# A change to a kernel

A Trainium2 kernel in raw Bass. Each change is traced through the code before it is run; then its result is given, and at the end why.

## The inputs

From the reference program:

~~~python
D_MODEL = 1024
BATCH = 1
SEQ = 256
DEPTH = 1
MIX_WIDTH = D_MODEL
SGU_GROUPS = 4
SGU_CH = D_MODEL // 8
SGU_WIDTH = SGU_GROUPS * SGU_CH
CHUNK = 128
DIFF_HEADS = 4
DIFF_QK_DIM = D_MODEL // 16
DIFF_V_DIM = 2 * DIFF_QK_DIM
DIFF_QK_WIDTH = DIFF_HEADS * 2 * DIFF_QK_DIM
DIFF_WIDTH = DIFF_HEADS * DIFF_V_DIM
Q_BLOCK = 128
IN_WIDTH = 2 * SGU_WIDTH + 2 * DIFF_QK_WIDTH + DIFF_WIDTH
MEM_LEN = 256
MEM_HEADS = 4
MEM_HEAD_DIM = D_MODEL // MEM_HEADS
MEM_WIDTH = MEM_HEADS * MEM_HEAD_DIM
N_GROUPS = 4
EXPERTS_PER_GROUP = 8
N_EXPERTS = N_GROUPS * EXPERTS_PER_GROUP
TOP_K = 2
D_EXPERT = D_MODEL // 2
EXPERT_BLOCK = 128
RMS_EPS = 1e-6
LN_EPS = 1e-5
DEPTH_2 = 2
N_A_LAYERS = (DEPTH_2 + 1) // 2
N_B_LAYERS = DEPTH_2 - N_A_LAYERS
HEAD_DIM = 64
MEM_WIDTH_2 = MEM_HEADS * HEAD_DIM
PRIMARY_WIDTH = D_MODEL - MEM_WIDTH_2
B_HEADS = PRIMARY_WIDTH // HEAD_DIM
CONV_CH = PRIMARY_WIDTH
CONV_WIDTH = 31
D_FF = 256 * ((8 * D_MODEL // 3 + 255) // 256)
MOBA_BLOCK = 256
def setup_inputs(seed=0):
    out = dict(first_inputs(seed))
    for name, value in second_inputs(seed + 1).items():
        if name != "x":
            out[name + "_2"] = value
    return out
def setup_inputs(seed=0):
    import zlib
    import numpy as np
    out = dict(_drawn_inputs(seed))
    spreads = {}
    factors = {'sgu_ln_b': 4.055,
     'lambda_k1': 4.47,
     'lambda_q2': 4.519,
     'norm_xq': 2.751,
     'norm_mem': 3.775,
     'b_router_group': 18.62,
     'b_router_expert': 7.278,
     'ffn1_norm_g_2': 8.0,
     'mix_norm_g_2': 8.0,
     'mem_norm_g_2': 8.0,
     'mem_q_norm_g_2': 8.0,
     'mem_k_norm_g_2': 8.0,
     'ffn2_norm_g_2': 8.0,
     'a_dw_bias_2': 33.752,
     'a_ln_g_2': 64.0,
     'a_ln_b_2': 64.0,
     'kv_norm_g_2': 36.081,
     'k_norm_g_2': 33.023,
     'b_q_norm_g_2': 40.185}
    for name, (base, spread) in spreads.items():
        noise = np.random.default_rng([zlib.crc32(name.encode()), seed]).standard_normal(out[name].shape)
        drawn = base * np.exp(spread * noise) if base else spread * noise
        out[name] = __import__('jax').numpy.asarray(drawn.astype(out[name].dtype))
    for name, factor in factors.items():
        out[name] = (out[name] * factor).astype(out[name].dtype)
    return out
~~~

## The kernel

This version passes the check below. Parts that the changes do not touch are left out, as marked.

~~~python
from contextlib import ExitStack
import concourse.bass as bass
import numpy as np
from concourse import mybir
P = 128
F32 = mybir.dt.float32
F32R = mybir.dt.float32r
BF16 = mybir.dt.bfloat16
I32 = mybir.dt.int32
U32 = mybir.dt.uint32
ALU = mybir.AluOpType
ACT = mybir.ActivationFunctionType
AX = mybir.AxisListType.X
TOK = 256
TT = TOK // P
D = 1024
KT = D // P
CW = 256
RAW = 6
SPLIT = 3
CH = KT * CW
D_FF = 2816
PAIRS = D_FF // CW
FT = D_FF // P
EXPERTS, GROUPS, D_EXPERT = 32, 4, 512
SLOTS = 32
EG = 4
MAX_ROUNDS = TOK // SLOTS
RMS_EPS, LN_EPS = 1e-6, 1e-5
# ... lines 30 to 34 left out
C_ID, C_ONES, C_BLK, C_ROT, C_LT, C_TRIL, C_ND, C_CAUSAL, C_SLOT, C_GRP, C_THR, C_FREQ, C_END = (
# ... lines 36 to 60 left out
G_MIX, G_XQ, G_MEM, G_FFN1, G_MIX2, G_MEM2, G_FFN2, G_KV, G_LNG, G_LNB, G_DWB, G_SGUB, G_A = (
    0, 8, 16, 24, 40, 56, 72, 88, 96, 102, 108, 114, 118)
CONV_TAPS, CONV_TILES = 31, 6
TAP_GROUPS = [(j, 4) for j in range(0, CONV_TAPS, 4)]
PE_TAPS = 12
TAP_GROUPS += [(j, 2) for j in range(0, PE_TAPS, 4)]
DW_ROWS = CONV_TAPS * CONV_TILES
G_DW, G_HEAD = 128, 128 + DW_ROWS
G_END = G_HEAD + 6
HG_MQ, HG_MK, HG_K, HG_Q = 0, 2, 4, 5
def weight_plan(w):
    plan = []
    def cols(name, layer, n, start=0):
        a = w[name][layer] if layer is not None else w[name]
        plan.extend((a, start + CW * i, "cols") for i in range(n))
# ... lines 76 to 89 left out
    for i in range(3):
        cols("a_w_in_2", 0, 1, CW * i)
        cols("a_w_in_2", 0, 1, CW * (3 + i))
    cols("a_w_in_2", 0, 1, CW * 6)
# ... lines 94 to 104 stand in the diff
    return plan, starts
def build(nc, ins, consts, out):
# ... lines 107 to 110 left out
    ffn_starts = [starts[f"ffn{i}"] for i in range(4)]
    in_ffn = {c for s in ffn_starts for c in range(s, s + 3 * PAIRS)}
    with ExitStack() as ctx:
        def sb(name, shape, dt=F32):
            return ctx.enter_context(nc.sbuf_tensor(name, shape, dt))
        def sem(name):
            return ctx.enter_context(nc.semaphore(name))
        ps = [ctx.enter_context(nc.psum_tensor(f"bank{i}", [P, 512], F32)) for i in range(8)]
# ... lines 119 to 139 left out
        prob_t = sb("prob_t", [P, 2, 512])
        cst = sb("cst", [P, C_END])
        cols = sb("cols", [P, G_END])
# ... lines 143 to 147 left out
        zeros = sb("zeros", [P, 512], BF16)
        picks = sb("picks", [P, 2, 2, 8], U32)
        extra_i = sb("extra_i", [P, 1], I32)
        ident = cst[:, C_ID:C_ID + P]
        ones = cst[:, C_ONES:C_ONES + P]
        blk64 = cst[:, C_BLK:C_BLK + P]
        rot = cst[:, C_ROT:C_ROT + P]
        before = cst[:, C_LT:C_LT + P]
        slot_row = cst[:, C_SLOT:C_SLOT + SLOTS]
        def area(at, *shape):
            n = int(np.prod(shape))
            v = arena[:, at:at + n]
            if len(shape) == 1:
                return v
            return v.rearrange("p (a b) -> p a b", a=shape[0])
# ... lines 163 to 182 left out
        kb_t, vb_a = area(6144, 6, TOK), area(7680, 2, 768)
        cos_t, sin_t = area(9216, TOK), area(9472, TOK)
        PADW = CONV_TAPS - 1 + TOK
        conv_in, conv_out = area(4096, 6, PADW), area(1024, 6, TOK)
        sig = area(2560, 2, TOK)
        diag = area(6144, 16, P)
        conv_sq = xn[:, :, :].rearrange("p t d -> p (t d)")[:, 0:CONV_TILES * TOK].rearrange("p (a b) -> p a b", a=CONV_TILES)
# ... lines 190 to 195 stand in the diff
            return small[:, at[0] - n:at[0]]
        sumsq, meansq, root, rstd = take(2), take(2), take(2), take(2)
        nmax, psum_e, rsum = take(8), take(8), take(8)
        oss, oms, ort, ors = take(8), take(8), take(8), take(8)
        bn6, bn2 = take(48), take(16)
# ... lines 201 to 210 left out
        kss, kms, krt, krs = take(16), take(16), take(16), take(16)
# ... lines 212 to 224 left out
        hi_ready, lo_ready = sem("hi_ready"), sem("lo_ready")
        chunk_used = sem("chunk_used")
        evac_a, evac_v = sem("evac_a"), sem("evac_v")
        ss_ready, ms_ready, rt_ready, xn_ready = [sem(n) for n in ("ss_ready", "ms_ready", "rt_ready", "xn_ready")]
        tr_done, xhi_ready, xlo_ready = sem("tr_done"), sem("xhi_ready"), sem("xlo_ready")
        s_full, nm_ready, e_ready, p_ready, t_done, pt_ready, o_done, o_hi, o_evac = [sem(n) for n in (
            "s_full", "nm_ready", "e_ready", "p_ready", "t_done", "pt_ready", "o_done", "o_hi", "o_evac")]
        sq_ready, hs_done, hms_ready, hrt_ready, hn_ready, rot_done = [sem(n) for n in (
# ... lines 233 to 240 stand in the diff
        outer_half = sem("outer_half")
        in_m2w = [sem(f"in_m2w{i}") for i in range(2)]
        in_m2r, m2_piece = sem("in_m2r"), sem("m2_piece")
        m2_turned, m2_x, m2_kv, m2_evac, m2_ms, m2_root, m2_rows, m2_back, m2_k = [sem(n) for n in (
            "m2_turned", "m2_x", "m2_kv", "m2_evac", "m2_ms", "m2_root", "m2_rows", "m2_back", "m2_k")]
        ffn_half, h_tile = sem("ffn_half"), sem("h_tile")
        gate0_done, up0_done, gate_part, up_part, gsum_ready, usum_ready, silu_ready, prod_ready, hhi_ready, hlo_ready = [sem(n) for n in (
            "gate0_done", "up0_done", "gate_part", "up_part", "gsum_ready", "usum_ready", "silu_ready", "prod_ready",
            "hhi_ready", "hlo_ready")]
        sig_ready, conv_ready, csum_done, cmu_ready, cent_ready, csq_ready, cms_ready, crt_ready, cn_ready, \
            csilu_ready, chi_ready, clo_ready = [sem(n) for n in (
# ... lines 252 to 257 stand in the diff
            "wt_copied", "o_copied", "wr_split", "h_added", "glu_done")]
        rope_half, rope_sin = sem("rope_half"), sem("rope_sin")
        r_scale, r_rows, r_cols, r_copied = [sem(n) for n in ("r_scale", "r_rows", "r_cols", "r_copied")]
        wr_ready, r_done, r_bias, r_exp, r_ediff, r_eexp, hot_ready, pos_done, extra_ready = [sem(n) for n in (
            "wr_ready", "r_done", "r_bias", "r_exp", "r_ediff", "r_eexp", "hot_ready", "pos_done",
            "extra_ready")]
        moe_done, out_done = sem("moe_done"), sem("out_done")
        def expert_sems(tag):
            return {n: sem(f"{tag}_{n}") for n in (
                "sel", "selw", "fill", "evac", "raw_used", "gu", "silu", "hm", "ht", "y_full", "y0", "y1", "spread")}
        main, over = expert_sems("moe"), expert_sems("over")
        in_taps = sem("in_taps")
# ... lines 270 to 277 stand in the diff
            seen[e] += 1
            evac_count[c] = (e, seen[e])
        def linear_bank(c):
            return ps[linear.index(c) % 4]
# ... lines 282 to 306 left out
        def stat_cols(u, tt=None):
            s = 2 * (u % 2 if u < 8 else u % 4)
            return slice(s, s + 2) if tt is None else slice(s + tt, s + tt + 1)
# ... lines 310 to 320 stand in the diff
        def turned_bank(head):
# ... lines 322 to 326 left out
        def _(sp):
# ... lines 328 to 339 left out
            def load_expert(x, parity, slot, sem_):
                a = ins[("w_gate", "w_up", "w_down")[slot // 2]][0].rearrange("e (p k) n -> p e (k n)", p=P)
                dst = expert_pair(parity, slot).rearrange("p (o s) n -> p o (s n)", o=1)
# ... lines 343 to 402 left out
        def _(pool):
# ... lines 404 to 432 left out
            for g, (j0, tile) in enumerate(TAP_GROUPS):
# ... lines 434 to 436 left out
                for t in range(2):
                    first = G_DW + 6 * j0 + tile + t
                    dst = diag[:, 8 * (g % 2):8 * (g % 2) + 8, :].rearrange("p (j t) c -> p j t c", t=2)[:, 0:taps_n, t, :]
                    ins_ = pool.tensor_tensor(dst, ident.unsqueeze(1).broadcast_to([P, taps_n, P]),
                                              cols[:, first:first + 6 * (taps_n - 1) + 1:6].unsqueeze(2).broadcast_to([P, taps_n, P]),
                                              ALU.mult)
# ... lines 443 to 449 stand in the diff
                return pe.matmul(dst, a_hi, b_lo, start=False, stop=last, skip_group_check=True)
            def turn(src, gained=True, kp0=0, fills=KT // 2):
                sem_, rows_written = gained
                first = n["turn"]
# ... lines 454 to 459 left out
                if rows_written > 1:
# ... lines 461 to 469 stand in the diff
                for i in range(ahead):
                    tiles(i, 1).then_inc(tr_done, 1)
                for i in range(ahead, fills):
                    pe.wait_ge(xlo_ready, first + i - 1)
# ... lines 474 to 476 left out
            def keep_busy(times, bank):
                for _ in range(times):
# ... lines 479 to 485 stand in the diff
                hi = whi[:, s, :].rearrange("p (k n) -> p k n", k=KT)
                lo = wlo[:, s, :].rearrange("p (k n) -> p k n", k=KT)
                for tt in range(TT):
                    for k in range(KT):
                        x_part(k, fresh and tt == 0)
                        mm = split_product(bank[:, tt * CW:tt * CW + CW], xhi[x][:, k, tt * P:tt * P + P],
                                           xlo[x][:, k, tt * P:tt * P + P], hi[:, k, :], lo[:, k, :], k == 0, k == KT - 1)
                mm.then_inc(chunk_used, 1)
            def linear_cols(c, x, fresh=False):
                bank, s = linear_bank(c), c % SPLIT
                start_linear(c)
                hi = whi[:, s, :].rearrange("p (k n) -> p k n", k=KT)
                lo = wlo[:, s, :].rearrange("p (k n) -> p k n", k=KT)
                for j in range(2):
                    for k in range(KT):
                        x_part(k, fresh and j == 0)
                        mm = split_product(bank[:, j * TOK:j * TOK + TOK], hi[:, k, j * P:j * P + P],
                                           lo[:, k, j * P:j * P + P], xhi[x][:, k, :], xlo[x][:, k, :], k == 0, k == KT - 1)
                mm.then_inc(chunk_used, 1)
# ... lines 505 to 510 left out
            def x_ready():
                pe.wait_ge(xlo_ready, n["turn"])
            def start_outer(c0):
                pe.wait_ge(lo_ready, c0 + 1)
                at = linear.index(c0)
                for c in linear[at - 4:at]:
                    e, count = evac_count[c]
                    pe.wait_ge(evac_a if e == "a" else evac_v, count)
# ... lines 519 to 558 left out
            def values(parts, hd, first=True):
                pe.wait_ge(pt_ready, hd + 1)
                if first and n["out"] >= 1:
                    pe.wait_ge(o_evac, n["out"] if hd <= 8 else n["out"] - 1)
                for rows_, cols_, pairs, st, sp_ in parts:
                    for i, (a, b) in enumerate(pairs):
                        mm = pe.matmul(out_bank(hd)[rows_, cols_], a, b, start=st and i == 0,
                                       stop=sp_ and i == len(pairs) - 1, skip_group_check=True)
                mm.then_inc(o_done, 1)
            def head_sums():
                pe.wait_ge(sq_ready, n["hs"] + 1)
                if n["hs"] >= 1:
                    pe.wait_ge(hms_ready, n["hs"])
                pe.matmul(ps[7][:, :], blk64, prob[:, 0, :], start=True, stop=True).then_inc(hs_done, 1)
                n["hs"] += 1
# ... lines 574 to 834 left out
            def rotate(heads, norms):
                pe.wait_ge(hn_ready, norms)
                if n["rot"] >= 1:
                    pe.wait_ge(rope_done, n["rot"])
                pe.matmul(ps[6][:, :], rot, heads, start=True, stop=True).then_inc(rot_done, 1)
                n["rot"] += 1
# ... lines 841 to 856 left out
            def attend(heads, beside=None):
                first, unit = n["head"], n["unit"]
# ... lines 859 to 869 left out
            def tap_group(g):
                j0, tile = TAP_GROUPS[g]
                last = min(CONV_TAPS if tile == 4 else PE_TAPS, CONV_TAPS) - 1
                pe.wait_ge(diag_ready, g + 1)
                for j in range(j0, min(j0 + 4, CONV_TAPS)):
                    for t in range(2):
# ... lines 876 to 885 stand in the diff
                    for k in range(KT):
                        x_part(k, fresh)
                        pe.matmul(bank[:, :], hi[:, k, :], x_both[x][:, k, :, :].rearrange("p b n -> p (b n)"),
                                  start=k == 0, stop=False, skip_group_check=True)
# ... lines 890 to 896 stand in the diff
                    pe.wait_ge(lo_ready, cb + 1)
# ... lines 898 to 902 left out
                    gate_or_up(gate, 1, ps[5], False).then_inc(chunk_used, 1)
# ... lines 904 to 909 stand in the diff
                    lo = wlo[:, slot, :].rearrange("p (k n) -> p k n", k=2)
                    for j in range(2):
                        pe.wait_ge(hlo_ready, 2 * i + (b + j + 1))
                        for tt in range(TT):
                            for half in range(2):
                                mm = split_product(ps[2 * tt + half][:, :], hh_hi[:, j, tt * P:tt * P + P],
                                                   hh_lo[:, j, tt * P:tt * P + P], hi[:, j, half * 512:half * 512 + 512],
                                                   lo[:, j, half * 512:half * 512 + 512], False, last and j == 1)
# ... lines 918 to 924 stand in the diff
                pair(PAIRS - 1, s % SPLIT, True)
# ... lines 926 to 974 left out
            keep_busy(14, ps[5])
            turn(xn, (xn_ready, 16))
# ... lines 977 to 1037 stand in the diff
        @block.scalar
        def _(act):
            n = {"warm": 0, "chunk": 0, "norm": 0, "turn": 0, "unit": 0, "head": 0, "ohi": 0, "hs": 0}
            def round_chunk(c):
                act.wait_ge(raw_in[c % RAW], landed(c))
                if c >= SPLIT:
                    act.wait_ge(chunk_used, c - SPLIT + 1)
                act.activation(whi[:, c % SPLIT, :], raw[:, c % RAW, :], ACT.Copy).then_inc(hi_ready, 1)
            def round_to(c):
                while n["chunk"] < min(c, n_chunks) and not (n["chunk"] == moe_at and not n.get("moe")):
                    round_chunk(n["chunk"])
                    n["chunk"] += 1
# ... lines 1050 to 1052 left out
            def row_stats(src, ready=None):
                i = n["norm"]
                warm(ACT.Sqrt)
                if n["turn"]:
                    act.wait_ge(tr_done, n["turn"])
                for tt in range(TT):
                    if ready is not None:
                        act.wait_ge(*ready[tt])
                    act.activation(xn[:, tt, :], src[:, tt, :], ACT.Square,
                                   accum_out=sumsq[:, tt:tt + 1]).then_inc(ss_ready, 1)
                act.wait_ge(ms_ready, i + 1)
                act.activation(root, meansq, ACT.Sqrt).then_inc(rt_ready, 1)
                n["norm"] += 1
            def split_turned(x, gain, kps=range(KT // 2)):
                for kp in kps:
                    fill = n["turn"]
                    act.wait_ge(tr_done, fill + 1)
                    for kk in range(2):
                        k = 2 * kp + kk
                        ins_ = act.activation(xhi[x][:, k, :], fill_bank(fill)[:, kk * TOK:kk * TOK + TOK], ACT.Copy,
                                              scale=1.0 if gain is None else gain_col(gain, k))
                    ins_.then_inc(xhi_ready, 1)
                    n["turn"] += 1
# ... lines 1076 to 1101 left out
            def bank_rows(c):
                return linear_bank(c)[:, :].rearrange("p (t n) -> p t n", t=2)
            def used(c):
                act.wait_ge(chunk_used, c + 1)
            def added(c0):
                return (evac_v, evac_count[c0 + 1][1]), (evac_v, evac_count[c0 + 3][1])
# ... lines 1108 to 1128 left out
            for c in range(10):
                round_to(c + 3)
                if c < 4:
                    used(c)
                    dst = (u_a if c < 2 else v_a)[:, :, (c % 2) * CW:(c % 2) * CW + CW]
                    act.activation(dst, bank_rows(c), ACT.Gelu).then_inc(evac_a, 1)
                if c == 4:
                    act.wait_ge(in_mem, 16)
# ... lines 1137 to 1144 stand in the diff
                    act.activation(sin_t, f_silu[:, 0, :], ACT.Sin).then_inc(rope_sin, 1)
                    act.activation(cos_t, f_silu[:, 0, :], ACT.Sin, scale=0.5).then_inc(rope_sin, 1)
            act.wait_ge(wt_ready, 1)
            act.activation(sgu_wt.rearrange("p a b -> p (a b)"), ps[4][:, :], ACT.Copy).then_inc(wt_copied, 1)
            round_to(13)
            split_turned(0, None, range(2))
            for hd in range(4):
                for _ in range(2):
                    exps(CAUSAL_W, prob[:, n["unit"] % 2, :], 2.0 ** (-8.0 * (hd + 1) / 4), False)
# ... lines 1154 to 1160 left out
                if hd == 3:
                    warm(ACT.Sqrt)
# ... lines 1163 to 1169 stand in the diff
            round_to(24)
            row_stats(h, added(18))
            split_turned(1, G_XQ)
            def queries(c):
                round_to(c + 3)
                used(c)
                act.activation(q1_t[:, 2 * (c - 22):2 * (c - 22) + 2, :], bank_rows(c), ACT.Copy).then_inc(evac_a, 1)
# ... lines 1177 to 1192 left out
            def head_squares(c):
                used(c)
                if n["hs"] >= 1:
                    act.wait_ge(hs_done, n["hs"])
                act.activation(prob[:, 0, :], linear_bank(c)[:, :], ACT.Square).then_inc(sq_ready, 1)
            def head_root():
                act.wait_ge(hms_ready, n["hs"] + 1)
                act.activation(prob[:, 1, :], prob[:, 1, :], ACT.Sqrt).then_inc(hrt_ready, 1)
                n["hs"] += 1
# ... lines 1202 to 1259 left out
            with act.If(extra > 0):
                with act.Fori(0, extra) as r:
                    with act.Fori(0, EXPERTS) as x:
                        step = EXPERTS * r + x + 1
                        act.wait_ge(over["fill"], step)
                        for k in range(KT):
                            act.activation(xg[:, k, 0:SLOTS], ps[5][:, SLOTS * k:SLOTS * k + SLOTS], ACT.Copy,
                                           scale=ffn_gain[:, k:k + 1])
                        act.activation(spread[:, 0, :], ps[5][:, 256:512], ACT.Copy).then_inc(over["evac"], 1)
                        expert_silu(over, step)
                        expert_out(over, 2 * step - 1)
            n["moe"] = True
            round_to(moe_at + 1)
# ... lines 1273 to 1282 stand in the diff
                            act.wait_ge(gate0_done, i + (PAIRS * q + 1))
                        else:
                            act.wait_ge(chunk_used, 3 * i + (s + 1))
                        act.activation(f_silu[:, j, :], ps[4 + j][:, TOK:2 * TOK], ACT.Copy).then_inc(gate_part, 1)
# ... lines 1287 to 1306 left out
            def mem2_keys():
                for layer in range(2):
                    act.wait_ge(m2_back, layer + 1)
                    for j in range(2):
                        ins_ = act.activation(k2_t[layer][:, j, :], ps[6 + layer][:, j * TOK:j * TOK + TOK], ACT.Copy,
                                              scale=cols[:, G_HEAD + HG_MK + layer:G_HEAD + HG_MK + layer + 1])
# ... lines 1313 to 1337 left out
                            exps(CAUSAL_W, prob_slot(n["unit"]), 1.0, False)
# ... lines 1339 to 1356 left out
            for ct in range(CONV_TILES + 1):
                if ct < CONV_TILES:
                    act.wait_ge(cn_ready, ct + 1)
                    act.activation(conv_sq[:, ct, :], conv_out[:, ct, :], ACT.Silu, scale=cols[:, G_LNG + ct:G_LNG + ct + 1],
                                   bias=cols[:, G_LNB + ct:G_LNB + ct + 1]).then_inc(csilu_ready, 1)
                if ct >= 1:
                    act.wait_ge(csilu_ready, ct)
                    act.activation(xhi[1][:, ct - 1, :], conv_sq[:, ct - 1, :], ACT.Copy).then_inc(chi_ready, 1)
            round_to(c0 + 13)
            row_stats(h, added(c0 + 7))
# ... lines 1367 to 1400 stand in the diff
        def _(dve):
            n = {"chunk": 0, "norm": 0, "turn": 0, "unit": 0, "head": 0, "out": 0, "hs": 0, "rot": 0, "link": 0, "outer": 0}
            def link(ins_):
                n["link"] += 1
                ins_.then_inc(v_link, 1)
                dve.wait_ge(v_link, n["link"])
# ... lines 1407 to 1410 left out
            def split_to(c):
                while n["chunk"] < min(c, n_chunks) and not (n["chunk"] == moe_at and not n.get("moe")):
                    split_chunk(n["chunk"])
                    n["chunk"] += 1
# ... lines 1415 to 1421 left out
            def normed_rows(src):
                row_scale()
                for tt in range(TT):
                    dve.tensor_scalar(xn[:, tt, :], src[:, tt, :], rstd[:, tt:tt + 1], None, ALU.mult).then_inc(xn_ready, 1)
            def split_turned(x, gain, kps=range(KT // 2)):
                for kp in kps:
                    fill = n["turn"]
# ... lines 1429 to 1439 left out
            def bank_rows(c):
                return linear_bank(c)[:, :].rearrange("p (t n) -> p t n", t=2)
            def used(c):
                dve.wait_ge(chunk_used, c + 1)
# ... lines 1444 to 1446 left out
            def add_to_h(c0):
                n["outer"] += 1
                for i in range(4):
                    if i == 0:
                        dve.wait_ge(outer_half, n["outer"])
                    if i == 2:
                        used(c0 + 3)
                    dst = h[:, i // 2, i % 2 * 512:i % 2 * 512 + 512]
                    dve.tensor_tensor(dst, dst, linear_bank(c0 + i)[:, :], ALU.add).then_inc(evac_v, 1)
                dve.wait_ge(evac_v, evac_count[c0 + 3][1])
                dve.tensor_copy(bn2[:, 0:1], rstd[:, 0:1]).then_inc(h_ready, 1)
# ... lines 1458 to 1518 left out
            for c in range(10):
# ... lines 1520 to 1533 left out
                if c == 5:
                    dve.wait_ge(evac_a, 4)
# ... lines 1536 to 1538 left out
                    link(ins_)
# ... lines 1540 to 1546 stand in the diff
                    dve.tensor_reduce(lams, lamv[:, 0:4:2, :], AX, ALU.add).then_inc(lam_ready, 1)
# ... lines 1548 to 1555 left out
                if c == 7:
# ... lines 1557 to 1561 left out
                    dve.tensor_scalar(cos_t, cos_t, -2.0, 1.0, ALU.mult, ALU.add)
                    dve.wait_ge(in_sgu, 48)
# ... lines 1564 to 1570 stand in the diff
                        ins_ = dve.tensor_scalar(v, v, bn2[:, 2 * i:2 * i + 1], ors[:, i:i + 1], ALU.subtract, ALU.mult)
# ... lines 1572 to 1587 left out
            for hd in range(4):
# ... lines 1589 to 1606 left out
                dve.tensor_copy(bn2[:, 0:1], rstd[:, 0:1]).then_inc(o_copied, 1)
# ... lines 1608 to 1614 stand in the diff
                    o = xn[:, tt, 512 + hd * P:512 + hd * P + P]
# ... lines 1616 to 1640 left out
            def head_norm(c, dst, gain):
                dve.wait_ge(hs_done, n["hs"] + 1)
                dve.tensor_scalar(prob[:, 1, :], ps[7][:, :], 1.0 / 64, RMS_EPS, ALU.mult, ALU.add).then_inc(hms_ready, 1)
                dve.wait_ge(hrt_ready, n["hs"] + 1)
                link(dve.reciprocal(prob[:, 1, :], prob[:, 1, :]))
                link(dve.scalar_tensor_tensor(dst, bank_rows(c), cols[:, G_HEAD + gain:G_HEAD + gain + 1],
                                              prob[:, 1, :].rearrange("p (a b) -> p a b", a=2), ALU.mult, ALU.mult))
                n["hs"] += 1
                dve.tensor_copy(bn2[:, 0:1], rstd[:, 0:1]).then_inc(hn_ready, 1)
                dve.tensor_copy(bn2[:, 2:3], rstd[:, 0:1]).then_inc(evac_v, 1)
# ... lines 1651 to 1787 left out
            with dve.If(extra > 0):
                with dve.Fori(0, extra) as r:
# ... lines 1790 to 1794 left out
                    with dve.Fori(0, EXPERTS) as x:
                        step = EXPERTS * r + x + 1
# ... lines 1797 to 1811 left out
            for tt in range(TT):
                for half in range(2):
                    dst = h[:, tt, half * 512:half * 512 + 512]
# ... lines 1815 to 1820 left out
            for tt in range(TT):
# ... lines 1822 to 1839 stand in the diff
                def hidden_tile(i, j):
                    dve.wait_ge(up_part, 2 * i + (b + j + 1))
                    dve.tensor_tensor(f_prod[:, j, :], f_prod[:, j, :], ps[6 + j][:, 0:TOK], ALU.add).then_inc(usum_ready, 1)
# ... lines 1843 to 1968 left out
            add_to_h(c0 + 7)
            normed_rows(h)
# ... lines 1971 to 2010 stand in the diff
_INS = ['x', 'mem', 'norm_mix', 'w_in', 'sgu_ln_g', 'sgu_ln_b', 'sgu_w', 'sgu_b', 'lambda_q1', 'lambda_k1', 'lambda_q2',
# ... lines 2012 to 2033 left out
~~~

## The check

Each version is built for the chip and then run in the instruction-level simulator with its race detector on. The run must end, and the outputs must be finite and agree with the reference within bounds. A version can fail by a data race, a semaphore race, a deadlock, NaN or inf, wrong values, a read of memory that it has not written, or a refusal by the build. The simulator fills memory that was never written with NaN and refuses most reads of bytes that still belong to an earlier tile.

## Change 1, to the kernel above

~~~diff
--- before.py
+++ after.py
@@ -94,11 +94,13 @@
     rows("w_o_2", 0, (3, 0, 1, 2))
     starts["ffn1"] = len(plan)
     ffn("ffn2_w_gate_2", "ffn2_w_up_2", "ffn2_w_down_2", 0)
-    cols("w_kv_2", None, 6)
     starts["ffn2"] = len(plan)
     ffn("ffn1_w_gate_2", "ffn1_w_up_2", "ffn1_w_down_2", 1)
+    for i in range(3):
+        cols("b_w_in_2", 0, 1, CW * i)
+        cols("w_kv_2", None, 1, CW * i)
     cols("b_w_in_2", 0, 1, CW * 3)
-    cols("b_w_in_2", 0, 3)
+    cols("w_kv_2", None, 3, CW * 3)
     rows("w_o_2", 1, range(4))
     starts["ffn3"] = len(plan)
     ffn("ffn2_w_gate_2", "ffn2_w_up_2", "ffn2_w_down_2", 1)
@@ -190,6 +192,7 @@
         qm_t = [area(8192, 2, TOK), area(5632, 2, TOK)]
         MEM2_SLOT = (4, 5)
         qb_t = area(4096, 6, TOK)
+        qk_sq, qk_turned, qk_scale = [area(1024, 512), area(1536, 512)], area(2048, 2, TOK), area(2560, 512)
         at = [0]
         def take(n):
             at[0] += n
@@ -233,8 +236,8 @@
             "sq_ready", "hs_done", "hms_ready", "hrt_ready", "hn_ready", "rot_done")]
         v_link = sem("v_link")
         cols_t, cols_ready, zero_ready = sem("cols_t"), sem("cols_ready"), sem("zero_ready")
-        bn_ready, bn_root, wt_done, wt_ready, vn_ready, sp_done, sgu_done = [sem(n) for n in (
-            "bn_ready", "bn_root", "wt_done", "wt_ready", "vn_ready", "sp_done", "sgu_done")]
+        wt_done, wt_ready, vn_ready, sp_done, sgu_done = [sem(n) for n in (
+            "wt_done", "wt_ready", "vn_ready", "sp_done", "sgu_done")]
         lam_ready, lam_exp, o_ss, o_ms, o_rt, mixed_ready = [sem(n) for n in (
             "lam_ready", "lam_exp", "o_ss", "o_ms", "o_rt", "mixed_ready")]
         h_ready = sem("h_ready")
@@ -252,6 +255,7 @@
                 "sig_ready", "conv_ready", "csum_done", "cmu_ready", "cent_ready", "csq_ready", "cms_ready",
                 "crt_ready", "cn_ready", "csilu_ready", "chi_ready", "clo_ready")]
         rope_done = sem("rope_done")
+        hr_ready, hb_done = sem("hr_ready"), sem("hb_done")
         diag_ready, diag_used, tap_done = [sem(n) for n in (
             "diag_ready", "diag_used", "tap_done")]
         wt_copied, o_copied, wr_split, h_added, glu_done = [sem(n) for n in (
@@ -270,8 +274,8 @@
         over_in, in_final = sem("over_in"), sem("in_final")
         alt_in = {i: sem(f"alt_in{i}") for i in range(0, RAW, 2)}
         linear = [c for c in range(n_chunks) if c not in in_ffn]
-        kv_at = starts["ffn1"] + 3 * PAIRS
-        act_evac = set(range(0, 4)) | set(range(22, 26)) | set(range(kv_at + 3, kv_at + 6))
+        last_mix = starts["ffn2"] + 3 * PAIRS
+        act_evac = set(range(0, 4)) | set(range(22, 26)) | set(range(last_mix, last_mix + 10))
         evac_count, seen = {}, {"a": 0, "v": 0}
         for c in linear:
             e = "a" if c in act_evac else "v"
@@ -310,11 +314,13 @@
         def slot_free(u):
             return u // 2 if u < 8 else max(4, u - 7)
         SPARE = {}
-        for phase, c in ((0, starts["ffn0"] + 3 * PAIRS + 8), (1, starts["ffn2"] + 3 * PAIRS + 5)):
+        for phase, c in ((0, starts["ffn0"] + 3 * PAIRS + 8), (1, last_mix + 6)):
             SPARE[phase] = [linear.index(c + i) % 4 for i in range(2)]
         WIDE_TURNS = (1, 2, 3, 4, 5, 6, 7, 8, 10, 11)
-        MIXED_TURN = 2
+        MIXED_TURN, KV_TURN = 2, 9
         def fill_bank(fill):
+            if fill // 4 == KV_TURN:
+                return ps[fill % 4]
             if fill // 4 == MIXED_TURN:
                 return ps[4 + (fill + 2) % 4]
             return ps[4 + fill % 4 if fill // 4 in WIDE_TURNS else 6 + fill % 2]
@@ -443,7 +449,7 @@
                 ins_.then_inc(diag_ready, 1)
         @block.tensor
         def _(pe):
-            n = {"turn": 0, "unit": 0, "head": 0, "out": 0, "hs": 0, "rot": 0}
+            n = {"turn": 0, "fresh": 0, "unit": 0, "head": 0, "out": 0, "hs": 0, "rot": 0}
             def split_product(dst, a_hi, a_lo, b_hi, b_lo, first, last):
                 pe.matmul(dst, a_hi, b_hi, start=first, stop=False, skip_group_check=True)
                 pe.matmul(dst, a_lo, b_hi, start=False, stop=False, skip_group_check=True)
@@ -461,9 +467,11 @@
                     pe.wait_ge(sem_, rows_written - 1)
                 else:
                     pe.wait_ge(sem_, rows_written)
-                ahead = min(fills, 4 if first // 4 in WIDE_TURNS else 2)
-                if first:
-                    pe.wait_ge(xlo_ready, first)
+                ahead = min(fills, 4 if first // 4 in WIDE_TURNS + (KV_TURN,) else 2)
+                if first // 4 != KV_TURN:
+                    n["fresh"] = first + fills - KT // 2
+                    if first:
+                        pe.wait_ge(xlo_ready, first)
                 for i in range(ahead):
                     tiles(i, 0)
                 pe.wait_ge(sem_, rows_written)
@@ -479,7 +487,7 @@
                     pe.matmul(bank[:, :], zeros[:, 0:P], zeros[:, :], start=True, stop=True, skip_group_check=True)
             def x_part(k, fresh):
                 if fresh and k % 2 == 0:
-                    pe.wait_ge(xlo_ready, n["turn"] - KT // 2 + k // 2 + 1)
+                    pe.wait_ge(xlo_ready, n["fresh"] + k // 2 + 1)
             def linear_rows(c, x, fresh=False):
                 bank, s = linear_bank(c), c % SPLIT
                 start_linear(c)
@@ -876,10 +884,11 @@
                         mm = pe.matmul(tap_bank[tile][:, t * TOK:t * TOK + TOK], diag[:, 8 * (g % 2) + 2 * (j % 4) + t, :],
                                        conv_in[:, tile + t, j:j + TOK], start=False, stop=j == last, skip_group_check=True)
                 mm.then_inc(diag_used, 1)
-            def swiglu(q, x, before_last=None):
+            def swiglu(q, x, before_last=None, late_clear=False):
                 s, b = ffn_starts[q], FT * q
-                for bank in range(4):
-                    pe.matmul(ps[bank][:, :], zeros[:, 0:P], zeros[:, :], start=True, stop=False, skip_group_check=True)
+                def clear():
+                    for bank in range(4):
+                        pe.matmul(ps[bank][:, :], zeros[:, 0:P], zeros[:, :], start=True, stop=False, skip_group_check=True)
                 def gate_or_up(slot, j, bank, fresh):
                     hi = whi[:, slot, :].rearrange("p (k n) -> p k n", k=KT)[:, :, j * P:j * P + P]
                     lo = wlo[:, slot, :].rearrange("p (k n) -> p k n", k=KT)[:, :, j * P:j * P + P]
@@ -890,7 +899,7 @@
                         mm = pe.matmul(bank[:, 0:TOK], lo[:, k, :], xhi[x][:, k, :], start=False, stop=k == KT - 1,
                                        skip_group_check=True)
                     return mm
-                def pair(i, phase, last):
+                def pair(i, phase, last, first=False):
                     cb = s + 3 * i
                     keys = last and before_last is not None
                     gate, up = phase % SPLIT, (phase + 1) % SPLIT
@@ -904,6 +913,9 @@
                     if keys:
                         pe.wait_ge(m2_k, 2)
                     gate_or_up(up, 1, ps[7], False).then_inc(chunk_used, 1)
+                    if first:
+                        x_ready()
+                        clear()
                     pe.wait_ge(lo_ready, cb + 3)
                     slot = (phase + 2) % SPLIT
                     hi = whi[:, slot, :].rearrange("p (k n) -> p k n", k=2)
@@ -918,7 +930,11 @@
                             if last and j == 1 and tt == 0:
                                 mm.then_inc(ffn_half, 1)
                     mm.then_inc(chunk_used, 1)
-                with pe.Fori(0, PAIRS - 1) as i:
+                if late_clear:
+                    pair(0, s % SPLIT, False, True)
+                else:
+                    clear()
+                with pe.Fori(int(late_clear), PAIRS - 1) as i:
                     pair(i, s % SPLIT, False)
                 if before_last is not None:
                     before_last()
@@ -977,61 +993,63 @@
             swiglu(1, 0)
             keep_busy(16, ps[7])
             turn(xn, (xn_ready, 18))
-            c0 = ffn_starts[1] + 3 * PAIRS
-            linear_cols(c0, 1, True)
             turn(xn, (xn_ready, 18))
-            linear_cols(c0 + 1, 1)
-            x_ready()
-            hs = n["hs"]
-            head_sums()
-            linear_cols(c0 + 2, 1)
-            rotate(kb_t[:, 0:2, :], hs + 1)
-            head_sums()
-            linear_rows(c0 + 3, 1)
-            rotate(kb_t[:, 2:4, :], hs + 2)
-            head_sums()
-            linear_rows(c0 + 4, 1)
-            rotate(kb_t[:, 4:6, :], hs + 3)
-            linear_rows(c0 + 5, 1)
-            pe.wait_ge(evac_a, evac_count[c0 + 5][1])
-            pe.wait_ge(rope_done, 3)
-            swiglu(2, 0)
+            swiglu(2, 0, late_clear=True)
             keep_busy(16, ps[7])
             turn(xn, (xn_ready, 20))
             c0 = ffn_starts[2] + 3 * PAIRS
-            linear_cols(c0, 1, True)
-            linear_cols(c0 + 1, 1)
             hs = n["hs"]
-            x_ready()
-            head_sums()
-            linear_cols(c0 + 2, 1)
-            head_sums()
-            linear_cols(c0 + 3, 1)
-            spare = linear_bank(c0)
-            rotate(qb_t[:, 0:2, :], hs + 2)
-            pe.wait_ge(evac_v, evac_count[c0][1])
-            keep_busy(8, spare)
-            head_sums()
-            keep_busy(14, spare)
+            def token_sums(i):
+                pe.wait_ge(sq_ready, hs + i + 1)
+                for tt in range(TT):
+                    for j in range(2):
+                        mm = pe.matmul(ps[6][:, 4 * tt + 2 * j:4 * tt + 2 * j + 2],
+                                       qk_sq[i % 2][:, j * TOK + tt * P:j * TOK + tt * P + P], blk64[:, 0:65:64],
+                                       start=True, stop=True, skip_group_check=True)
+                mm.then_inc(hs_done, 1)
+            def rotated(i):
+                pe.wait_ge(evac_a, evac_count[c0 + i][1])
+                heads = (qb_t, kb_t)[i % 2][:, i // 2 * 2:i // 2 * 2 + 2, :]
+                pe.matmul(ps[4][:, :], rot, heads.rearrange("p a b -> p (a b)"), start=True, stop=True).then_inc(rot_done, 1)
+            def token_scales(i):
+                pe.wait_ge(hr_ready, i + 1)
+                if i >= 1:
+                    pe.wait_ge(rope_done, i)
+                for j in range(2):
+                    for tt in range(TT):
+                        mm = pe.transpose(ps[7][:, j * TOK + tt * P:j * TOK + tt * P + P],
+                                          qk_scale[:, (2 * tt + j) * P:(2 * tt + j) * P + P], ident)
+                mm.then_inc(hb_done, 1)
+            for i in range(7):
+                if i == 1:
+                    x_ready()
+                linear_cols(c0 + i, i % 2, i == 0)
+                if i >= 2:
+                    token_scales(i - 2)
+                if i >= 1:
+                    token_sums(i - 1)
+                    rotated(i - 1)
+            linear_rows(c0 + 7, 1)
+            token_scales(5)
+            token_sums(6)
             def beside_heads(step):
                 if step == 0:
-                    rotate(qb_t[:, 2:4, :], hs + 3)
-                    keep_busy(8, spare)
-                    head_sums()
-                    keep_busy(16, spare)
-                if step == 1:
-                    rotate(qb_t[:, 4:6, :], hs + 4)
-                    keep_busy(8, spare)
+                    token_scales(6)
+                    pe.wait_ge(hms_ready, hs + 7)
                 if step == 2:
+                    linear_rows(c0 + 8, 1)
+                    pe.wait_ge(hn_ready, hs + 1)
+                    pe.wait_ge(evac_a, evac_count[c0 + 7][1])
+                if step == 3:
                     pe.wait_ge(rope_done, 6)
-                if 2 <= step < 16:
-                    keep_busy(2, spare)
-            pe.wait_ge(rope_done, 4)
+                if step == 5:
+                    linear_rows(c0 + 9, 1)
+            pe.wait_ge(rope_done, 5)
             attend([causal_head(head) for head in range(12)] + [memory_head(1, head) for head in range(4)], beside_heads)
             pe.wait_ge(o_evac, n["out"])
-            start_outer(c0 + 4)
+            start_outer(c0 + 10)
             for i in range(4):
-                linear_outer(c0 + 4, i, i, 0)
+                linear_outer(c0 + 10, i, i, 0)
             keep_busy(14, ps[5])
             turn(xn, (xn_ready, 22))
             swiglu(3, 1)
@@ -1137,8 +1155,8 @@
                     row_stats(mem_a)
                 if c == 6:
                     split_turned(1, G_MEM)
-                    act.wait_ge(bn_ready, 1)
-                    act.activation(ort, oms, ACT.Sqrt).then_inc(bn_root, 1)
+                    act.wait_ge(o_ms, 1)
+                    act.activation(ort, oms, ACT.Sqrt).then_inc(o_rt, 1)
                     act.wait_ge(lam_ready, 1)
                     act.activation(lame, lams, ACT.Exp).then_inc(lam_exp, 1)
                     act.wait_ge(rope_half, 1)
@@ -1163,7 +1181,7 @@
                 for tt in range(TT):
                     act.activation(u_a[:, tt, hd * P:hd * P + P], xn[:, tt, 512 + hd * P:512 + hd * P + P],
                                    ACT.Square, accum_out=oss[:, 2 * hd + tt:2 * hd + tt + 1]).then_inc(o_ss, 1)
-            act.wait_ge(o_ms, 1)
+            act.wait_ge(o_ms, 2)
             act.activation(ort, oms, ACT.Sqrt).then_inc(o_rt, 1)
             round_to(22)
             split_turned(0, None, range(2, 4))
@@ -1273,10 +1291,12 @@
             act.wait_ge(moe_done, 1)
             row_stats(h, ((h_added, 1), (h_added, 2)))
             round_to(moe_at + 2)
-            def swiglu(q, before_last=None):
+            def swiglu(q, before_last=None, beside_first=None):
                 s = ffn_starts[q]
                 warm(ACT.Silu)
                 round_to(s + 3)
+                if beside_first is not None:
+                    beside_first()
                 def gate_and_up(i):
                     for j in range(2):
                         if j == 0:
@@ -1367,34 +1387,47 @@
             split_turned(0, G_FFN2)
             swiglu(1)
             row_stats(h, ((h_tile, 3), (h_ready, 6)))
-            split_turned(1, G_KV)
-            c0 = ffn_starts[1] + 3 * PAIRS
             split_turned(0, G_FFN1 + 8)
-            for i in range(3):
-                round_to(c0 + i + 4)
-                head_squares(c0 + i)
-                head_root()
-            for i in range(3):
-                round_to(c0 + i + 6)
-                used(c0 + 3 + i)
-                act.activation(vb_a[:, :, i * CW:i * CW + CW], bank_rows(c0 + 3 + i), ACT.Copy).then_inc(evac_a, 1)
-            round_to(c0 + 9)
-            swiglu(2)
+            swiglu(2, beside_first=lambda: split_turned(1, G_KV))
             row_stats(h, ((h_tile, 4), (h_ready, 7)))
-            split_turned(1, G_MIX2 + 8)
+            split_turned(0, G_MIX2 + 8)
             c0 = ffn_starts[2] + 3 * PAIRS
-            for i in range(3):
-                round_to(c0 + i + 4)
-                head_squares(c0 + i)
-                head_root()
-            round_to(c0 + 7)
+            hs = n["hs"]
+            def query_or_key(i, dst, gain):
+                used(c0 + i)
+                if i >= 2:
+                    act.wait_ge(hs_done, hs + i - 1)
+                act.activation(qk_sq[i % 2], linear_bank(c0 + i)[:, :], ACT.Square).then_inc(sq_ready, 1)
+                act.activation(dst, bank_rows(c0 + i), ACT.Copy,
+                               scale=cols[:, G_HEAD + gain:G_HEAD + gain + 1]).then_inc(evac_a, 1)
+            def token_root():
+                act.wait_ge(hms_ready, n["hs"] + 1)
+                act.activation(krt[:, 0:8], kms[:, 0:8], ACT.Sqrt).then_inc(hrt_ready, 1)
+                n["hs"] += 1
+            def values(i):
+                used(c0 + 7 + i)
+                act.activation(vb_a[:, :, i * CW:i * CW + CW], bank_rows(c0 + 7 + i), ACT.Copy).then_inc(evac_a, 1)
+            for i in range(7):
+                round_to(c0 + i + 3)
+                if i < 6:
+                    query_or_key(i, (qb_t, kb_t)[i % 2][:, i // 2 * 2:i // 2 * 2 + 2, :], (HG_Q, HG_K)[i % 2])
+                else:
+                    query_or_key(i, qm_t[1], HG_MQ + 1)
+                if i >= 1:
+                    token_root()
+            round_to(c0 + 10)
+            values(0)
+            token_root()
             def beside_heads(step):
-                if step == 0:
-                    head_squares(c0 + 3)
-                    head_root()
+                if step == 3:
+                    values(1)
+                    round_to(c0 + 11)
+                if step == 6:
+                    values(2)
+                    round_to(c0 + 13)
             attend([CAUSAL_W] * 12 + [512] * 4, 0, range(8), beside_heads)
-            round_to(c0 + 10)
-            row_stats(h, added(c0 + 4))
+            round_to(c0 + 16)
+            row_stats(h, added(c0 + 10))
             split_turned(1, G_FFN2 + 8)
             swiglu(3)
         @block.vector
@@ -1540,7 +1573,7 @@
                     for i in range(8):
                         ins_ = dve.bn_aggr(bn2[:, 2 * i:2 * i + 2], bn6[:, 6 * i:6 * i + 6])
                     link(ins_)
-                    dve.tensor_scalar(oms, bn2[:, 1:16:2], LN_EPS, None, ALU.add).then_inc(bn_ready, 1)
+                    dve.tensor_scalar(oms, bn2[:, 1:16:2], LN_EPS, None, ALU.add).then_inc(o_ms, 1)
                 if c == 6:
                     dve.wait_ge(in_bc, 16 * 8)
                     link(dve.tensor_tensor(lamv[:, 0:4:2, :], lamv[:, 0:4:2, :], lamv[:, 1:4:2, :], ALU.mult))
@@ -1564,7 +1597,7 @@
                     for g in range(4):
                         ins_ = dve.tensor_tensor(sgu_w[:, g, :], sgu_w[:, g, :], cst[:, C_TRIL:C_TRIL + P], ALU.mult)
                     ins_.then_inc(wt_done, 1)
-                    dve.wait_ge(bn_root, 1)
+                    dve.wait_ge(o_rt, 1)
                     link(dve.reciprocal(ors, ort))
                     for i in range(8):
                         v = v_a[:, i // 4, (i % 4) * P:(i % 4) * P + P]
@@ -1608,7 +1641,7 @@
             split_to(21)
             dve.wait_ge(o_ss, 8)
             dve.tensor_scalar(oms, oss, 1.0 / P, RMS_EPS, ALU.mult, ALU.add).then_inc(o_ms, 1)
-            dve.wait_ge(o_rt, 1)
+            dve.wait_ge(o_rt, 2)
             link(dve.reciprocal(ors, ort))
             for hd in range(4):
                 for tt in range(TT):
@@ -1822,18 +1855,11 @@
                 ins_ = dve.scalar_tensor_tensor(h[:, tt, :], h[:, tt, :], rstd[:, tt:tt + 1], gain_b, ALU.mult, ALU.mult)
                 ins_.then_inc(h_tile if tt == 0 else h_ready, 1)
             dve.wait_ge(h_ready, 3)
-            def rope(qk):
-                dve.wait_ge(rot_done, n["rot"] + 1)
-                half_turned = prob_t[:, 0, :].rearrange("p (a b) -> p a b", a=2)
-                for j in range(2):
-                    dve.tensor_tensor(half_turned[:, j, :], ps[6][:, j * TOK:j * TOK + TOK], sin_t, ALU.mult)
-                    ins_ = dve.tensor_tensor(qk[:, j, :], qk[:, j, :], cos_t, ALU.mult)
-                link(ins_)
-                dve.tensor_tensor(qk, qk, half_turned, ALU.add).then_inc(rope_done, 1)
-                n["rot"] += 1
-            def swiglu(q):
+            def swiglu(q, beside_first=None):
                 s, b = ffn_starts[q], FT * q
                 split_to(s + 3)
+                if beside_first is not None:
+                    beside_first()
                 def gate_sum(i, j):
                     dve.wait_ge(gate_part, 2 * i + (b + j + 1))
                     dve.tensor_tensor(f_silu[:, j, :], f_silu[:, j, :], ps[4 + j][:, 0:TOK], ALU.add).then_inc(gsum_ready, 1)
@@ -1971,40 +1997,59 @@
             split_turned(0, G_FFN2)
             swiglu(1)
             normed_rows(h)
-            split_turned(1, G_KV)
-            c0 = ffn_starts[1] + 3 * PAIRS
-            split_to(c0 + 2)
             split_turned(0, G_FFN1 + 8)
-            for i in range(3):
-                split_to(c0 + i + 4)
-                head_norm(c0 + i, kb_t[:, 2 * i:2 * i + 2, :], HG_K)
+            swiglu(2, beside_first=lambda: split_turned(1, G_KV))
+            normed_rows(h)
+            split_turned(0, G_MIX2 + 8)
+            c0 = ffn_starts[2] + 3 * PAIRS
+            def token_means():
+                dve.wait_ge(hs_done, n["hs"] + 1)
+                dve.tensor_scalar(kms[:, 0:8], ps[6][:, 0:8], 1.0 / 64, RMS_EPS, ALU.mult, ALU.add).then_inc(hms_ready, 1)
+            def token_scales():
+                dve.wait_ge(hrt_ready, n["hs"] + 1)
+                link(dve.reciprocal(krs[:, 0:8], krt[:, 0:8]))
+                dve.tensor_copy(qk_scale.rearrange("p (s d) -> p s d", s=8),
+                                krs[:, 0:8].unsqueeze(2).broadcast_to([P, 8, 64])).then_inc(hr_ready, 1)
+                n["hs"] += 1
+            def rope(qk):
+                dve.wait_ge(rot_done, n["rot"] + 1)
+                dve.tensor_tensor(qk_turned, ps[4][:, :].rearrange("p (a b) -> p a b", a=2),
+                                  sin_t.unsqueeze(1).broadcast_to([P, 2, TOK]), ALU.mult)
+                n["rot"] += 1
+            def rope_sum(qk):
+                link(dve.tensor_tensor(qk, qk, cos_t.unsqueeze(1).broadcast_to([P, 2, TOK]), ALU.mult))
+                link(dve.tensor_tensor(qk, qk, qk_turned, ALU.add))
+            def scaled(i, qk):
+                dve.wait_ge(hb_done, i + 1)
+                dve.tensor_tensor(qk, qk, ps[7][:, :].rearrange("p (a b) -> p a b", a=2),
+                                  ALU.mult).then_inc(rope_done if i < 6 else hn_ready, 1)
+            def heads_of(i):
+                return (qb_t, kb_t)[i % 2][:, i // 2 * 2:i // 2 * 2 + 2, :]
+            def turned_and_means(i):
+                token_means()
+                rope(heads_of(i))
+                token_scales()
+                rope_sum(heads_of(i))
+            for i in range(7):
+                split_to(c0 + i + 3)
+                if i >= 2:
+                    scaled(i - 2, heads_of(i - 2))
                 if i >= 1:
-                    rope(kb_t[:, 2 * i - 2:2 * i, :])
-            for i in range(3):
-                split_to(c0 + i + 7)
-                if i == 1:
-                    rope(kb_t[:, 4:6, :])
-            swiglu(2)
-            normed_rows(h)
-            split_turned(1, G_MIX2 + 8)
-            c0 = ffn_starts[2] + 3 * PAIRS
-            split_to(c0 + 4)
-            head_norm(c0, qm_t[1], HG_MQ + 1)
-            split_to(c0 + 5)
-            head_norm(c0 + 1, qb_t[:, 0:2, :], HG_Q)
-            split_to(c0 + 6)
-            rope(qb_t[:, 0:2, :])
-            head_norm(c0 + 2, qb_t[:, 2:4, :], HG_Q)
+                    turned_and_means(i - 1)
+            split_to(c0 + 10)
+            scaled(5, heads_of(5))
+            token_means()
+            token_scales()
             def beside_heads(step):
                 if step == 0:
-                    rope(qb_t[:, 2:4, :])
-                    head_norm(c0 + 3, qb_t[:, 4:6, :], HG_Q)
-                    split_to(c0 + 7)
-                if step == 1:
-                    rope(qb_t[:, 4:6, :])
+                    scaled(6, qm_t[1])
+                if step == 3:
+                    split_to(c0 + 11)
+                if step == 6:
+                    split_to(c0 + 13)
             attend([CAUSAL_W] * 12 + [512] * 4, 0, range(8), beside_heads)
-            split_to(c0 + 10)
-            add_to_h(c0 + 4)
+            split_to(c0 + 16)
+            add_to_h(c0 + 10)
             normed_rows(h)
             split_turned(1, G_FFN2 + 8)
             swiglu(3)
~~~

### Trace

1. Hunks in order.
 - The plan: `ffn1` is followed directly by `ffn2`. Then come q0,k0,q1,k1,q2,k2, memory query, v0..v2 and four output rows.
 - New views: `qk_sq` (arena 1024..2048), `qk_turned` (2048..2560), `qk_scale` (2560..3072).
 - `bn_ready`/`bn_root` are folded into `o_ms`/`o_rt`; `hr_ready` and `hb_done` are added.
 - `act_evac` becomes ten chunks from `last_mix`; `SPARE[1]` moves to `last_mix + 6`.
 - `KV_TURN = 9` uses banks 0-3; `n["fresh"]` replaces `n["turn"] - 4`.
 - `swiglu` gains `late_clear` (PE) and `beside_first` (ACT, DVE).
 - The key, query and value section is rewritten on PE, ACT and DVE, using banks 4, 6 and 7 and `kms/krt/krs`.

2. Plan arithmetic. One FFN is 33 chunks. `ffn2` moves from 39 to 33 after `ffn1`; both are 3 mod 6, so the RAW and SPLIT phases hold. The tail grows from 8 to 14 chunks, so `ffn3` keeps its index. The SP load code is left out; nothing printed conflicts with these phases.

3. Can the merged `o_ms` be met by the wrong increment? The first increment is the layer-norm one, and ACT waits 1. The second follows `dve.wait_ge(o_ss, 8)`, whose increments ACT issues after its first wait. DVE waits `o_rt` 1, then 2, and ACT's second `ort` write waits `o_ms` 2. `oms` and `ort` are both protected on reuse by those waits.

4. Turn numbering. The xn waits 18, 18, 20, 22 belong to turns 8, 9, 10, 11, as the old `WIDE_TURNS`, which omits 9, agrees. Turn 8 is fills 32..35 in banks 4-7; turn 9 is fills 36..39 in `ps[fill % 4]`, banks 0-3. ACT and DVE take `split_turned(0, G_FFN1 + 8)` first and `G_KV` second, the same order.

5. Turn 9 skips the wait on `xlo_ready`. Are banks 0-3 still being read? They last held FFN output, which DVE adds to `h` before `normed_rows`; PE waits `xn_ready` 18. Fills 32..35 sit in other banks. Before the next writes to banks 0-3, `x_ready()` waits `xlo_ready` 40 and only then does `clear()` run. The pair's down products come after it.

6. `fresh` for FFN 2: turn 8 sets `n["fresh"] = 32`, turn 9 leaves it. The x parts therefore wait 33..36, the fills of x 0. The argument passed for pair 0's first gate is in a left-out line. `pair(0, ...)` plus `Fori(1, PAIRS - 1)` plus the last pair covers 11 pairs once.

7. Deadlock at `beside_first`? ACT's `round_to(s + 3)` needs chunk_used up to s, already reached. PE issues turn 9 before pair 0, so `tr_done` 37..40 arrives. PE's `x_ready` needs only the split, which ACT and DVE do before their gate work. No cycle.

8. x buffers. Queries read x 0 (chunks 0,2,4,6), keys x 1 (1,3,5), values x 1. FFN 2 reads x 0 only, so KV in x 1 survives. Turn 10 overwrites x 0 after FFN 2's matmuls; the Trainium skill's tensor page says matmuls complete in program order. The outer product later reads x 0; chunk 6 was its last reader before attention.

9. Shapes. `token_sums` gives [128 tokens, 2] per (tt, j) at column 4tt+2j of bank 6. Each matmul has `start=True`; the Trainium skill's PSUM page says that clears bits, not data, so the other columns stay. `qk_scale` expands column s to 64 values. The transpose of block 2tt+j lands at j*256+tt*128, channel by token. Rotation is linear and the scale is one per head and token, so scaling after rotation gives the same value. The fp32 operands and transpose output are legal; each DVE instruction has at most one PSUM input.

10. Trips. At i=1 PE waits `x_ready` (44), which frees banks 4-7 from turn 10, then sums 0 and rotation 0. At i=3: chunk 3; scales 1 wait `hr_ready` 2 and `rope_done` 1; sums 2; rotation 2. Is bank 4 still read by DVE's rope 1? `hr_ready` 2 is raised after rope 1 and a linked reciprocal on the FIFO vector queue. Bank 6 is covered by the same increment, since means 1 precede it. Bank 7 is covered by `rope_done` i, from `scaled(i - 1)`. After the loop scales 5 wait 6 and 5, then sums 6.

11. SBUF reuse. `qk_sq[i % 2]` is rewritten after `hs_done` hs+i-1, which is sums i-2. `qk_scale` is rewritten after `scaled(i - 2)` has waited `hb_done` i-1. `kms` is rewritten after the previous `hrt_ready`, `krt` after the new `hms_ready`. The in-place rotary sum follows `rot_done`, so PE has finished reading the head. `rope_sum` links both instructions before `scaled` reads `qk`.

12. Progress. DVE at i=6 splits up to chunk 8, needing ACT's rounding, which needs chunk 5 used; PE used it at i=5. ACT root 5 needs means 5, which need sums 5 at PE i=6, whose squares ACT made at i=5. The seventh root needs sums 6, issued before attention. DVE step 0 waits `hb_done` 7, which PE gives at step 0 from `hr_ready` 7. No cycle there.

13. Values. PE waits `evac_a` for v0 at step 2, but no wait names v1 or v2 before `start_outer`. Can PE read `vb_a` early? ACT evacuates v1 at step 3 and v2 at step 6. Heads 4 and 8 are the first to need them, and `values` waits `pt_ready` `hd + 1`. If their exponentials follow those evacuations on ACT's FIFO queue, this chain closes it; the attend body is left out.

14. Banks in attention. Chunks 8 and 9 take L+0 and L+1 mod 4; the spares are L+2 and L+3, disjoint. v0 occupies a spare, but ACT evacuates it before any exponential. Bank 6 waits `hms_ready` hs+7 at step 0; bank 7 waits `hn_ready` hs+1 at step 2. First use inside `attend` is hidden. `rope_done` 5 and then 6 cover heads 8-11.

15. Counts at the end: evacuations are ten for ACT in chunk order and four for DVE. `start_outer(c0 + 10)` waits chunks 6..9. The removed `rope_done` 3 and `evac_a` waits guarded only the removed section. New arena ranges coincide with `conv_out` and `sig`, finished in the earlier mix; other views there are not printed.

16. Forecast: no fault follows from the printed lines. The riskiest new access is turn 9 in banks 0-3 ahead of the FFN clear, closed by `x_ready()` before `clear()`. Hidden bank use in early attention steps is the remaining doubt. The version should pass.

Verdict before the run: it passes the check (chance of passing: 75 in 100).

### Result

The version passed the check. It also gave the right result on a Trainium2 chip.

## Why change 1 passed

A near version was refused by the build:

~~~text
AssertionError: matmul: the stationary operand (lhsT) lowers to [[640, 128], [1, 2], [0, 64]], which must be a [K, M] pattern with exactly one free dimension (got 3 dims including the partition dim); slice or rearrange lhsT so its free dims merge (the compiler back end: "RHS AP can only have one free dimension")
  line 2074, in kernel: build(nc, ins, consts, out)
  line 450, in build: @block.tensor
  line 1028, in _: token_scales(i - 2)
  line 1021, in token_scales: mm = pe.transpose(ps[7][:, j * TOK + tt * P:j * TOK + tt * P + P], scale, ident)
~~~

From that version to this one:

~~~diff
--- before.py
+++ after.py
@@ -193,5 +193,5 @@
         MEM2_SLOT = (4, 5)
         qb_t = area(4096, 6, TOK)
-        qk_sq, qk_turned = [area(1024, 512), area(1536, 512)], area(2048, 2, TOK)
+        qk_sq, qk_turned, qk_scale = [area(1024, 512), area(1536, 512)], area(2048, 2, TOK), area(2560, 512)
         at = [0]
         def take(n):
@@ -1018,6 +1018,6 @@
                 for j in range(2):
                     for tt in range(TT):
-                        scale = krs[:, 4 * tt + 2 * j:4 * tt + 2 * j + 2].unsqueeze(2).broadcast_to([P, 2, 64])
-                        mm = pe.transpose(ps[7][:, j * TOK + tt * P:j * TOK + tt * P + P], scale, ident)
+                        mm = pe.transpose(ps[7][:, j * TOK + tt * P:j * TOK + tt * P + P],
+                                          qk_scale[:, (2 * tt + j) * P:(2 * tt + j) * P + P], ident)
                 mm.then_inc(hb_done, 1)
             for i in range(7):
@@ -2008,5 +2008,7 @@
             def token_scales():
                 dve.wait_ge(hrt_ready, n["hs"] + 1)
-                dve.reciprocal(krs[:, 0:8], krt[:, 0:8]).then_inc(hr_ready, 1)
+                link(dve.reciprocal(krs[:, 0:8], krt[:, 0:8]))
+                dve.tensor_copy(qk_scale.rearrange("p (s d) -> p s d", s=8),
+                                krs[:, 0:8].unsqueeze(2).broadcast_to([P, 8, 64])).then_inc(hr_ready, 1)
                 n["hs"] += 1
             def rope(qk):
~~~

The easiest place to break is the stationary operand of the transpose in `token_scales`. Each token and head has one scale, and the transpose must spread it over 64 channels. The near version passed `krs[...].unsqueeze(2).broadcast_to([P, 2, 64])` straight to `pe.transpose`. The build refused it: lhsT lowered to `[[640, 128], [1, 2], [0, 64]]`. The steps 1 by 2 and 0 by 64 cannot merge into one free dimension, and the rule, stated by the message, is a [K, M] pattern with exactly one. No printed skill page states it.

This version does the broadcast in a vector copy, where it is a source: `dve.tensor_copy(qk_scale..., krs[:, 0:8].unsqueeze(2).broadcast_to([P, 8, 64]))`. The transpose then reads the contiguous 128-column slice `qk_scale[:, (2 * tt + j) * P:(2 * tt + j) * P + P]`.

The added stage needs at least three orders. `link(dve.reciprocal(krs[:, 0:8], krt[:, 0:8]))` holds the copy until the reciprocal completes; the Trainium skill's VectorE page says the drain does not make a same-engine read-after-write safe. `hr_ready` now rides on the copy, so PE waits for the full buffer. In the other direction, `scaled(i - 2)` waits `hb_done` before the next copy overwrites it. Dropping any of these orders was not run.

The trace in hindsight. The forecast was right. Steps 9 to 11 decided it: the layout of the eight scale blocks, the `hr_ready`, `rope_done` and `hb_done` counts, and the reuse of `qk_scale`. Step 9 called the fp32 operands legal without counting the free dimensions of the stationary operand, the very rule that refused the near version; the contiguous slice does satisfy it. Steps 13 and 14 rested on the left-out body of `attend`, step 6 on the argument of pair 0's first gate, step 2 on the SP load code, and step 15 on unprinted views. The pass settles these doubts for the simulated run, and the chip gave the right result, though that run alone does not prove every order.

To carry over. When a broadcast view becomes the stationary operand of a matmul or transpose, check that its free dimensions merge into one; if the broadcast is first copied to a buffer, check that the copy waits for its source, carries the ready signal, and waits for the last reader before the next write.
